# A change to a kernel

A Trainium2 kernel in Tile. Each change is traced through the code before it is run; then its result is given, and at the end why.

## The inputs

From the reference program:

~~~python
D_MODEL = 1024
BATCH = 1
SEQ = 512
DEPTH = 1
CTX_LEN = 256
GRID_W = 64
HY_WIDTH = 512
HY_BANDS = 16
HY_EMB = 2 * HY_BANDS + 1
HY_FILTER_ORDER = 64
HY_DECAY_TARGET = 1e-2
HY_DECAY_SHORT = 0.3
HY_DECAY_LONG = 1.5
RW_HEADS = 8
RW_HEAD = 64
RW_WIDTH = RW_HEADS * RW_HEAD
LORA_W = 64
LORA_A = 64
LORA_G = 128
RW_LN_EPS = 64e-5
SCAN_DIRECTIONS = (False, True)
HY_COLS = 3 * HY_WIDTH
RW_COLS = 3 * RW_WIDTH + LORA_W + LORA_A + LORA_G
GATE_COLS = 2 * D_MODEL
IN_COLS = HY_COLS + RW_COLS + GATE_COLS
RW_SPLITS = (RW_WIDTH, 2 * RW_WIDTH, 3 * RW_WIDTH, 3 * RW_WIDTH + LORA_W, 3 * RW_WIDTH + LORA_W + LORA_A)
STATE_LO = RW_WIDTH
STATE_HI = 3 * RW_WIDTH + LORA_W + LORA_A
N_EXPERTS = 16
D_EXPERT = 2048
EC_CAPACITY = 2
NORM_EPS = 1e-6
DEPTH_2 = 2
CHUNK = 64
N_MIXERS = 2
N_HEADS = 16
HEAD_DIM = D_MODEL // N_HEADS
IDX_HEADS = 8
IDX_DIM = 64
TOPK_MAX = 256
Q_BLOCK = 128
ROPE_THETA = 10000.0
SSM_GROUP = 16
N_GROUPS = D_MODEL // SSM_GROUP
SSM_STATE = 64
def setup_inputs(seed=0):
    out = dict(first_inputs(seed))
    for name, value in second_inputs(seed + 1).items():
        if name != "x":
            out[name + "_2"] = value
    return out
def setup_inputs(seed=0):
    import zlib
    import numpy as np
    out = dict(_drawn_inputs(seed))
    spreads = {}
    factors = {'hy_ffn_b1': 3.422,
     'hy_freq': 3.239,
     'rw_ln_b': 3.473,
     'norm_mix_2': 8.0,
     'norm_ffn_2': 6.951,
     'attn_q_gain_2': 8.0,
     'attn_k_gain_2': 8.0,
     'ssm_a_re_2': 64.0,
     'ssm_a_im_2': 39.192,
     'ssm_log_dt_2': 47.376,
     'ssm_b_re_2': 51.28,
     'ssm_b_im_2': 53.08,
     'ssm_c_re_2': 51.896,
     'ssm_c_im_2': 56.672,
     'ffn_conv_b_2': 7.473}
    for name, (base, spread) in spreads.items():
        noise = np.random.default_rng([zlib.crc32(name.encode()), seed]).standard_normal(out[name].shape)
        drawn = base * np.exp(spread * noise) if base else spread * noise
        out[name] = jnp.asarray(drawn.astype(out[name].dtype))
    for name, factor in factors.items():
        out[name] = (out[name] * factor).astype(out[name].dtype)
    return out
~~~

## The kernel

This version passes the check below. Parts that the changes do not touch are left out, as marked.

~~~python
import math
from contextlib import ExitStack
from itertools import chain, cycle, islice
import numpy as np
import concourse.bacc as bacc
import concourse.bass as bass
import concourse.tile as tile
from concourse import mybir
from concourse.bass_utils import run_bass_kernel_spmd
F32 = mybir.dt.float32
BF16 = mybir.dt.bfloat16
F32R = mybir.dt.float32r
# ... lines 13 to 15 left out
OP = mybir.AluOpType
AX = mybir.AxisListType
PSUM = bass.MemoryType.PSUM
T, TC, D, P = 512, 256, 1024, 128
# ... lines 20 to 22 left out
CH = 64
NCH = NS // CH
# ... lines 25 to 29 left out
def ap(v, off, dims):
    return bass.AP(tensor=v.tensor, offset=v.offset + off, ap=[list(v.ap[0])] + [list(d) for d in dims])
COLS = {}
def _cols(inp):
    parts, at = [], 0
# ... lines 35 to 50 left out
def _consts():
    f8 = np.float64
    out = {}
    t = np.arange(T, dtype=f8)[:, None]
    f = np.arange(T, dtype=f8)[None, :]
    ang = 2 * np.pi * ((t * f) % 1024) / 1024
    cosm, sinm = np.cos(ang), np.sin(ang)
    sinm[:, 0] = np.where(np.arange(T) % 2 == 0, 1.0, -1.0)
# ... lines 59 to 63 left out
    out["k_idft"] = inv.astype(np.float32)
    tl = np.linspace(0.0, 1.0, T, dtype=np.float32)[:, None]
    av = (np.float32(2.0 * math.pi / T) * np.arange(T, dtype=np.float32))[:, None]
    bands = np.linspace(1e-4, 15, 16, dtype=np.float32)
    ba = bands * av
    feat = np.concatenate([tl, np.cos(ba), -np.sin(ba)], -1)
    out["k_feat"] = np.ascontiguousarray(feat.T.astype(np.float32))
    deltas = np.abs(np.linspace(math.log(1e-2) / 1.5, math.log(1e-2) / 0.3, 512, dtype=np.float32))
    dec = np.exp(-tl * deltas).astype(np.float32).reshape(TT, P, 512).transpose(1, 0, 2)
    out["k_dec"] = dec
    i = np.arange(P)
    h = i // 64
    misc = {}
# ... lines 77 to 83 stand in the diff
    misc["inv"] = np.repeat((10000.0 ** (-np.arange(32, dtype=f8) / 32))[None, :], P, 0)
    misc["eye16"] = (i[:, None] % 16 == np.arange(16)[None, :]) * 1.0
    misc["iota"] = np.repeat(np.arange(T)[None, :], P, 0) * 1.0
    misc["tcol"] = np.arange(TT)[None, :] * P + i[:, None] * 1.0
    misc["reset"] = np.repeat((np.arange(T) % CH != 0)[None, :], P, 0) * 1.0
    at, arr = 0, []
    for n, a in misc.items():
        MISC[n] = (at, a.shape[1])
        at += a.shape[1]
        arr.append(a)
    out["k_misc"] = np.concatenate(arr, 1).astype(np.float32)
    return out
MISC = {}
def prep(inp, moe=True):
    g = {k: np.asarray(v) for k, v in inp.items()}
    o = dict(_consts())
# ... lines 100 to 153 left out
class K:
    def __init__(self, tc, I, O, dbg=()):
        self.tc, self.nc, self.I, self.O, self.dbg = tc, tc.nc, I, O, dbg
        self.top = ExitStack()
        self.flip = 0
    def pool(self, es, name, bufs=1, space=None, side=None):
# ... lines 160 to 162 left out
        return es.enter_context(self.tc.tile_pool(name=name, bufs=bufs, **kw))
# ... lines 164 to 166 left out
    def start(self):
        nc, I = self.nc, self.I
        es = self.top
        self.per = self.pool(es, "per")
# ... lines 171 to 175 left out
        self.misc = self.per.tile([P, I["k_misc"].shape[1]], F32, name="misc")
        nc.sync.dma_start(self.misc, I["k_misc"])
        self.ident = self.m("ident")
# ... lines 179 to 187 left out
    def m(self, n):
        a, w = MISC[n]
        return self.misc[:, a:a + w]
# ... lines 191 to 193 left out
    def psum(self, tag="mm", bufs=2, shape=(P, 512), name=None):
        return self.ps.tile(list(shape), F32, name=name or tag, tag=tag, bufs=bufs)
# ... lines 196 to 200 left out
        self.ps = self.pool(self.pes, f"ps{self.pid}", space=PSUM)
# ... lines 202 to 208 left out
    def split(self, x, pool, tag, bufs=1, hi=None):
# ... lines 210 to 238 left out
        mm(ps, a[0], b[0], start=start, stop=False)
        mm(ps, a[0], b[1], start=False, stop=False)
        mm(ps, a[1], b[0], start=False, stop=stop)
# ... lines 242 to 246 left out
        nc.scalar.activation(th, cv, AF.Tanh, scale=0.5)
# ... lines 248 to 253 left out
        ps = self.psum("ch", 2)
# ... lines 255 to 265 left out
    def to_cols(self, R, dst, bias, row=0):
        nc = self.nc
        ps = self.psum("tr", 2)
# ... lines 269 to 273 left out
    def mod_cols(self, src, which, dst, bias, pool, gate=None, post=None, tags=("wa",)):
        nc = self.nc
        V = nc.vector
# ... lines 277 to 293 left out
        ps = self.psum(self.mtag, 2)
        for j in range(16):
            nc.tensor.matmul(ps[:, j:j + 1], acc[:, P * j:P * j + P], self.m("ones"), start=True, stop=True,
                             skip_group_check=True)
# ... lines 298 to 319 left out
        for _ in islice(self.bg, n):
            pass
    def spread(self, row, dst):
        self.nc.scalar.dma_start(dst, bass.AP(tensor=row.tensor, offset=row.offset, ap=[[0, P], [1, D]]))
# ... lines 324 to 334 left out
    def ada(self, l, pool):
        V = self.nc.vector
        mod = self.ada_c[l]
        A = pool.tile([P, 2, KD], F32, name=f"adaA{l}")
        V.scalar_tensor_tensor(A[:, 0], mod[:, 8:16], 1.0, self.col("norm_mix_2", KD * l, KD), op0=OP.add, op1=OP.mult)
        return dict(A=A, B=(mod[:, 0:8], mod[:, 24:32]), l=l)
# ... lines 341 to 358 left out
    def norm_T(self, src, n, A, B, dst, pool, tag, lo=None, evac=None, hkw=dict(bufs=4), tags=("tr",)):
# ... lines 360 to 369 left out
        for k0 in range(0, KD, m):
            ps = [self.psum(tags[k % len(tags)], 2) for k in range(k0, k0 + m)]
            for i in range(n):
                for k in range(k0, k0 + m):
                    nc.tensor.matmul(ps[k - k0][:, P * i:P * i + P], src[:, i, P * k:P * k + P], dg[i], start=True, stop=True,
                                     skip_group_check=True)
# ... lines 376 to 401 left out
    def first(self):
        nc, tc, I = self.nc, self.tc, self.I
        per = self.per
# ... lines 405 to 414 left out
        with ExitStack() as es:
# ... lines 416 to 420 left out
            with ExitStack() as hes:
                hp = self.pool(hes, "hp")
                with ExitStack() as es2:
# ... lines 424 to 439 left out
                    self.norm_T(x, TT, A1, lat[:, 0:8], self.hT[0], w2, "x", lo=self.hT[1], hkw=dict(tag="hx"))
# ... lines 441 to 451 left out
    def hy_out(self):
        nc, I = self.nc, self.I
        for c in range(KD):
# ... lines 455 to 459 left out
            o = self.rw["wk"].tile([P, T], F32, name="hyo")
            nc.scalar.activation(o, ps, AF.Copy)
            nc.gpsimd.dma_start(self.mhd[c], o)
    def fill(self, pool):
        nc, I = self.nc, self.I
        for w_, dst in (("wgh", self.mhd), ("wgr", self.grd)):
            for c in range(KD):
                ps = self.psum("sm", 1)
                self.h_mm(ps, I[w_][c], "wf", self.nwf, nc.gpsimd)
                g = self.rw["wk"].tile([P, T], F32, name="hyo")
                nc.scalar.activation(g, ps, AF.Tanh, scale=0.5)
                nc.gpsimd.tensor_scalar(g, g, 0.5, 0.5, op0=OP.mult, op1=OP.add)
                if w_ == "wgh":
                    h = self.rw["wk"].tile([P, T], F32, name="hyi")
                    nc.gpsimd.dma_start(h, self.mhd[c])
                    nc.gpsimd.tensor_tensor(g, g, h, op=OP.mult)
                nc.gpsimd.dma_start(dst[c], g)
    def skip(self, moe):
        xp = self.xp = self.pool(self.top, "xp", side="right")
# ... lines 479 to 487 left out
        with ExitStack() as es:
            w1 = self.pool(es, "w1")
            self.silu_vec(w1)
            self.mtag = "tr"
# ... lines 492 to 514 left out
        ps = self.psum("mm", self.nmm)
# ... lines 516 to 525 left out
    def taps(self, out, ps, n, mid, prev, nxt, bias=0.0):
        nc = self.nc
        nc.scalar.activation(out, ps, AF.Identity, scale=mid, bias=bias)
        nc.vector.scalar_tensor_tensor(out[:, 1:n], ps[:, 0:n - 1], prev, out[:, 1:n], op0=OP.mult, op1=OP.add)
        nc.vector.scalar_tensor_tensor(out[:, 0:n - 1], ps[:, 1:n], nxt, out[:, 0:n - 1], op0=OP.mult, op1=OP.add)
    mtag = "ch"
    nmm, nwi, nwf, wit = 2, None, 6, "w"
    def rwkv(self):
        nc, I = self.nc, self.I
        V, G = nc.vector, nc.gpsimd
        es = ExitStack()
        self.nwi, self.wit = 5, "wi"
        with es:
            cst = self.pool(es, "rwc")
            wk = self.pool(es, "rwk")
            wupa = cst.tile([P, 2, 512], F32, name="wupa")
            nc.scalar.dma_start(wupa[0:64], I["wup"])
            nc.scalar.dma_start(wupa[64:128], I["aup"])
            mid = cst.tile([P, 14], F32, name="mumid")
            mu0, mu1 = self.col("rw_mu", 0, 14), self.col("rw_mu", 14, 14)
            V.tensor_tensor(mid, mu0, mu1, op=OP.add)
            V.tensor_scalar(mid, mid, -1.0, 1.0, op0=OP.mult, op1=OP.add)
            h = cst.tile([P, 2, 8], F32, name="halfb")
            V.tensor_scalar(h[:, 0], self.col("rw_w0", 0, 8), 0.5, None, op0=OP.mult)
            V.tensor_scalar(h[:, 1], self.col("rw_a0", 0, 8), 0.5, None, op0=OP.mult)
# ... lines 551 to 563 stand in the diff
            nc.scalar.activation(LL[0:64], LL[0:64], AF.Tanh)
            B = [dict(cts=(2 * i, 2 * i + 1), n=TC, LL=LLc) for i in range(2)] + [dict(cts=(i,), n=T, LL=LL) for i in range(4)]
            self.rw_start(B[0])
            self.rw_gram(B[0])
            for i in range(len(B) + 1):
                if i < len(B):
                    self.rw_inverse(B[i])
                if i:
                    self.rw_chain(B[i - 1])
                if i and B[i - 1]["out"]:
                    self.rw_end(B[i - 1])
                if i < len(B):
                    self.rw_blocks(B[i])
# ... lines 577 to 584 left out
            self.dump("d_S0", S0)
    def mix(self, i, ps, out):
        mid, mu0, mu1 = self.rw["mid"], self.col("rw_mu", 0, 14), self.col("rw_mu", 14, 14)
        self.taps(out, ps, out.shape[1], mid[:, i:i + 1], mu0[:, i:i + 1], mu1[:, i:i + 1])
    def rw_gate(self):
        nc, wk = self.nc, self.rw["wk"]
        sg = wk.tile([P, T], F32, name="hyi")
        self.mix(13, self.win_mm(25), sg)
        nc.scalar.activation(sg, sg, AF.Tanh, scale=0.5)
        nc.gpsimd.tensor_scalar(sg, sg, 0.5, 0.5, op0=OP.mult, op1=OP.add)
        gup = self.wslot("gup", 512, "wf", self.nwf)
        nc.sync.dma_start(gup, self.I["gup"])
        for ct in range(4):
            pg = self.psum("sm", 1)
            nc.tensor.matmul(pg, gup[:, P * ct:P * ct + P], sg, start=True, stop=True)
            g = wk.tile([P, T], F32, name="hyo")
            nc.scalar.activation(g, pg, AF.Copy)
            nc.gpsimd.dma_start(self.rgd[:, ct], g)
    def rw_end(self, b):
        nc = self.nc
# ... lines 605 to 612 stand in the diff
        V.tensor_tensor(yr, yr, pr, op=OP.mult)
        V.tensor_scalar(yr, yr, self.col("rw_ln_g", ct), self.col("rw_ln_b", ct), op0=OP.mult, op1=OP.add)
        if ct == 3:
            V.tensor_tensor(self.yl, yr, kms, op=OP.add)
        else:
            G.tensor_tensor(yr, yr, kms, op=OP.add)
            nc.gpsimd.dma_start(self.yrd[:, ct], yr)
    def head_rstd(self, sq, n, scale, eps, wk, tag, ring, bufs=2, floor=False):
        nc = self.nc
        m = n // P
        pn = self.psum(ring, bufs)
        for i in range(m):
            nc.tensor.matmul(pn[:, 2 * i:2 * i + 2], sq[:, P * i:P * i + P], self.m("ind2"), start=True,
                             stop=True, skip_group_check=True)
# ... lines 627 to 629 left out
        else:
            nc.vector.tensor_scalar(rn, pn[:, :2 * m], scale, eps, op0=OP.mult, op1=OP.add)
        nc.gpsimd.tensor_tensor(rn, rn, self.mhalf[:, :2 * m], op=OP.pow)
        pt = self.psum(ring, bufs)
        nc.tensor.transpose(pt[:2 * m, :P], rn, self.ident)
        rt = wk.tile([2 * m, P], F32, name="rt" + tag)
        nc.vector.tensor_copy(rt, pt[:2 * m, :P])
        pr = self.psum(ring, bufs)
        for i in range(m):
            for h in range(2):
                nc.tensor.matmul(pr[64 * h:64 * h + 64, P * i:P * i + P],
                                 self.ident[:2 * m, 2 * i + h:2 * i + h + 1].to_broadcast([2 * m, 64]), rt,
                                 start=True, stop=True, skip_group_check=True)
        return pr[:, :n]
    def rw_page(self, name, tag, w=1024):
        return self.rw["wk"].tile([P, w], F32, name=name, tag=tag)
    def rw_start(self, b):
        nc, C = self.nc, self.rw
        V, G = nc.vector, nc.gpsimd
        n, wk, LL, page = b["n"], C["wk"], b["LL"], self.rw_page
        out = b["out"] = n == T
        npr, nch = n // P, n // CH
        for nm, w, m in (("k", 16, 4), ("v", 20, 8)) + ((("r", 12, 0),) if out else ()):
            b[nm] = wk.tile([P, T], F32, name="z" + nm, bufs=1 if nm == "r" else 2)
            for i, ct in enumerate(b["cts"]):
                self.mix(m + ct, self.win_mm(w + ct, not out), b[nm][:, n * i:n * i + n])
        kk = wk.tile([P, T], F32, name="kk")
        for i, ct in enumerate(b["cts"]):
            nc.scalar.activation(kk[:, n * i:n * i + n], b["k"][:, n * i:n * i + n], AF.Copy, scale=self.col("rw_k_k", ct))
        sq = page("ksq", "q3", T)
        nc.scalar.activation(sq, kk, AF.Square)
        pr = self.head_rstd(sq, T, 1.0, 1e-24, wk, "k", "mm", floor=True)
        V.tensor_tensor(kk, kk, pr, op=OP.mult)
        if out:
            b["kms"] = wk.tile([P, T], F32, name="kms", bufs=3)
            b["y"] = wk.tile([P, T], F32, name="yr")
        chains = b["chains"] = []
        for i, ct in enumerate(b["cts"]):
            z = {nm: b[nm][:, n * i:n * i + n] for nm in ("k", "v", "r") if nm in b}
            z["kk"] = kk[:, n * i:n * i + n]
            chains += [dict(z, ct=ct, d=d) for d in range(2)]
        for j, c in enumerate(chains):
# ... lines 672 to 674 left out
            c["ch"] = slice(o // CH, o // CH + nch)
            c["pr"] = slice(npr * j, npr * j + npr)
        PC = b["PC"] = wk.tile([P, 16], F32, name="PC", bufs=2)
        BK = b["BK"] = self.w1.tile([P, 8, 256], F32, name="BK", tag="h8", bufs=2)
        AR = b["AR"] = wk.tile([P, 8, 256], F32, name="AR", bufs=2)
        E0 = -0.5 * math.exp(-0.5)
        for h in range(2):
            cs = chains[h * len(chains) // 2:(h + 1) * len(chains) // 2]
            th, ta = page("th", "q0", T), page("ta", "q1", T)
            for c in cs:
                for j, dst in enumerate((th, ta)):
                    rows = slice(64 * j, 64 * j + 64)
                    ps = self.psum("mm", 2)
                    nc.tensor.matmul(ps[:, :n], C["wupa"][rows, c["d"], P * c["ct"]:P * c["ct"] + P], LL[rows, :n],
                                     start=True, stop=True)
                    nc.scalar.activation(dst[:, c["sl"]], ps[:, c["na"]], AF.Tanh, scale=0.5,
                                         bias=C["halfb"][:, j, 4 * c["d"] + c["ct"]:4 * c["d"] + c["ct"] + 1])
            nc.scalar.activation(th, th, AF.Copy, scale=E0, bias=E0)
            V.tensor_tensor_scan(th, self.m("reset"), th, 0.0, op0=OP.mult, op1=OP.add)
            EN = th.rearrange("p (c t) -> p c t", t=CH)
            E = page("E", "q2", 520).rearrange("p (c t) -> p c t", t=CH + 1)
            last = EN[:, :, CH - 1:CH]
            V.tensor_tensor(E[:, :, 1:], EN, last.to_broadcast([P, 8, CH]), op=OP.subtract)
            V.tensor_scalar(E[:, :, 0:1], last, -1.0, None, op0=OP.mult)
            nc.scalar.activation(PC[:, 8 * h:8 * h + 8, None], last, AF.Exp)
            nc.scalar.activation(EN, E[:, :, 1:], AF.Exp, scale=-1.0)
            nc.scalar.activation(E, E, AF.Exp)
            km = b["kms"] if out and h == 0 else page("km", "q3", T)
            for c in cs:
                s, na, ct = c["sl"], c["na"], c["ct"]
                nc.scalar.activation(km[:, s], ta[:, s], AF.Identity, scale=C["ka"][:, 0, ct:ct + 1], bias=C["ka"][:, 1, ct:ct + 1])
                G.tensor_tensor(km[:, s], km[:, s], c["k"][:, na], op=OP.mult)
# ... lines 707 to 709 left out
            G.tensor_tensor(ap(BK[:, 4 * h:4 * h + 4], 0, [[256, 4], [192, 2], [1, 64]]),
                            km.rearrange("p (n c t) -> p n c t", t=64, c=2),
                            EN.rearrange("p (n c) t -> p n c t", c=2), op=OP.mult)
            for c in cs:
                Ec = E[:, c["ch"]]
                V.tensor_tensor(ap(AR[:, c["pr"]], 64, [[256, npr], [-64, 2], [1, 64]]),
                                c["kk"][:, c["na"]].rearrange("p (n c t) -> p n c t", t=64, c=2),
                                Ec[:, :, 0:64].rearrange("p (n c) t -> p n c t", c=2), op=OP.mult)
                if out:
                    V.tensor_tensor(ap(AR[:, c["pr"]], 192, [[256, npr], [-64, 2], [1, 64]]),
                                    c["r"][:, c["na"]].rearrange("p (n c t) -> p n c t", t=64, c=2),
                                    Ec[:, :, 1:65].rearrange("p (n c) t -> p n c t", c=2), op=OP.mult)
        if out:
            G.tensor_tensor(b["kms"], b["kms"], km[:, ::-1], op=OP.add)
        if out:
            ct, kms = b["cts"][0], b["kms"]
            V.scalar_tensor_tensor(kms, kms, self.col("rw_r_k", ct), b["r"], op0=OP.mult, op1=OP.mult)
            ps = self.psum("tr", 2)
            nc.tensor.matmul(ps, self.m("bd1"), kms, start=True, stop=True)
            V.tensor_tensor(kms, ps, b["v"], op=OP.mult)
    def rw_gram(self, b):
        nc, out = self.nc, b["out"]
        g = b["GA"] = self.rw["wk"].tile([P, 2, 2, 8, CH], F32, name="GA", bufs=1)
        gs = [g]
        if out:
            b["GR"] = self.w1.tile([P, 2, 2, 8, CH], F32, name="GR", tag="y8", bufs=2)
            gs.append(b["GR"])
        m = len(gs)
        def mask(r, rs, dims):
            return ap(self.m("gmask")[rs], CH * r, dims)
        nch = 8 // m
        for c0 in range(0, 16, nch):
            pg = [self.psum("tr", 2) for _ in range(2)]
            for c in range(c0, c0 + nch):
                p, i = c % 2, c // 2
                for hh in range(2):
                    hs = slice(64 * hh, 64 * hh + 64)
                    nc.tensor.matmul(pg[hh][:, CH * m * (c - c0):CH * m * (c - c0 + 1)], b["BK"][hs, i, P * p:P * p + P],
                                     ap(b["AR"][hs, i], 64 * (1 - p), [[P, m], [1, CH]]), start=True, stop=True,
                                     skip_group_check=True)
            for hh in range(2):
                for r in range(m):
                    for rs, o, st in ((slice(0, P), 0, 1024),) if r else ((slice(0, 64), 1024, -1024), (slice(64, P), 0, 1024)):
                        dst = ap(gs[r][rs], o + 512 * hh + CH * (c0 // 2), [[CH, nch // 2], [st, 2], [1, CH]])
                        src = ap(pg[hh][rs], CH * r, [[2 * CH * m, nch // 2], [CH * m, 2], [1, CH]])
                        if hh:
                            nc.vector.tensor_tensor(dst, src, mask(r, rs, [[0, nch // 2], [0, 2], [1, CH]]), op=OP.mult)
                        else:
                            nc.scalar.activation(dst, src, AF.Copy)
# ... lines 759 to 761 left out
        nc.gpsimd.tensor_tensor(h, h, mask(0, slice(0, P), [[0, 8], [1, CH]]), op=OP.mult)
        if out:
            h = ap(b["GR"], 0, [[1024, 2], [CH, 8], [1, CH]])
            nc.gpsimd.tensor_tensor(h, h, mask(1, slice(0, P), [[0, 2], [0, 8], [1, CH]]), op=OP.mult)
    def rw_inverse(self, b):
        nc, page = self.nc, self.rw_page
        V, G = nc.vector, nc.gpsimd
        GA = b["GA"]
        L = page("L", "i0").rearrange("p (t s) -> p t s", s=32)
        V.transpose(L, ap(GA, 0, [[1, 32], [32, 2], [CH, 16]]))
        Xi = page("Xi", "i1").rearrange("p (t s) -> p t s", s=32)
        G.memset(Xi, 0.0)
        G.memset(ap(Xi, 0, [[33, 32]]), 1.0)
        tmp = page("Xt", "i2", 256)
        for s in range(31):
            m, k = 31 - s, s + 1
            o = tmp[:, :m * k].rearrange("p (t s) -> p t s", s=k)
            V.tensor_tensor(o, L[:, s + 1:, s:s + 1].to_broadcast([P, m, k]), Xi[:, s:s + 1, :k].to_broadcast([P, m, k]), op=OP.mult)
            V.tensor_tensor(Xi[:, s + 1:, :k], Xi[:, s + 1:, :k], o, op=OP.add)
        b["Xi"] = Xi
    def rw_blocks(self, b):
        nc, page = self.nc, self.rw_page
        V, G = nc.vector, nc.gpsimd
        wk, GA, Xi = self.rw["wk"], b["GA"], b["Xi"]
        TTt = b["TTt"] = wk.tile([P, 16, 64], F32, name="TTt", bufs=1)
        X1 = page("X1", "i0").rearrange("p (u s) -> p u s", s=32)
        V.transpose(ap(X1, 0, [[1, 32], [32, 32]]), ap(Xi, 0, [[1, 32], [32, 32]]))
        V.transpose(ap(TTt, 0, [[1, 32], [32, 2], [64, 16]]), Xi)
        for q in (1, 3):
            G.memset(TTt[32 * q:32 * q + 32, :, 0:32], 0.0)
        FT = page("FT", "i1", T).rearrange("p (u t) -> p u t", t=32)
        pf = self.psum("ch", 2)
        for u in range(16):
            for q in (0, 2):
                qs = slice(32 * q, 32 * q + 32)
                nc.tensor.matmul(pf[32 * q + 32:32 * q + 64, 32 * u:32 * u + 32], GA[qs, 0, u // 8, u % 8, 32:64],
                                 X1[qs, u], start=True, stop=True, skip_group_check=True, tile_position=(32 * q, 32 * q + 32))
        for q in (1, 3):
            nc.scalar.activation(FT[32 * q:32 * q + 32], pf[32 * q:32 * q + 32], AF.Copy)
        po = self.psum("ch", 2)
        for u in range(16):
            for q in (1, 3):
                qs = slice(32 * q, 32 * q + 32)
                nc.tensor.matmul(po[32 * q - 32:32 * q, 32 * u:32 * u + 32], FT[qs, u], TTt[qs, u, 32:64],
                                 start=True, stop=True, skip_group_check=True, tile_position=(32 * q, 32 * q - 32))
        for q in (0, 2):
            nc.scalar.activation(TTt[32 * q:32 * q + 32, :, 32:64], po[32 * q:32 * q + 32].rearrange("p (u t) -> p u t", t=32), AF.Copy)
    def rw_rows(self, b):
        nc, ident = self.nc, self.ident
        wk, chains, GA = self.rw["wk"], b["chains"], b["GA"]
        npr = b["n"] // P
        BK = b["BK"]
        vs = self.rw_page("vs", "vs", T)
        rev = [c for c in chains if c["d"]]
# ... lines 816 to 824 stand in the diff
                c = chains[i // npr]
                v = c["vs" if c["d"] else "v"][:, P * (i % npr):P * (i % npr) + P]
                nc.tensor.transpose(ps[:, P * x:P * x + P], v, ident)
            pv = ps.rearrange("p (n c) -> p n c", c=P)
            for x, g in enumerate(gg):
                UV = wk.tile([P, 2, 2, P], F32, name="UV", bufs=4)
                nc.scalar.activation(UV[0:64, :, 0], pv[0:64, 2 * x:2 * x + 2], AF.Copy)
# ... lines 832 to 837 stand in the diff
                    nc.tensor.transpose(ps[:, P * c:P * c + P], BK[:, g + c // 2, P * (c % 2):P * (c % 2) + P], ident)
                t = wk.tile([P, 2, 2, P], F32, name="BKt", bufs=4)
                nc.scalar.activation(t.rearrange("p a b c -> p (a b c)"), ps, AF.Copy)
                for y in range(2):
                    b["BKt"][g + y] = t[:, y]
            ps = self.psum("ch", 2)
            for x, i in enumerate(pairs):
                for p in range(2):
                    vr = slice(64 * p, 64 * p + 64)
                    us = slice(64 * (1 - p), 64 * (1 - p) + 64)
                    for hh in range(2):
# ... lines 849 to 923 stand in the diff
        a = wk.tile([n, T], F32, name="sa", bufs=2)
        nc.scalar.activation(a, ps, AF.Identity, scale=freq, bias=bias)
        self.sin_reduce(a, wk, [n, T], tile_tag="ft")
        nc.scalar.activation(a, a, AF.Sin)
        return a
    def sin_reduce(self, a, wk, shape, tag="", tile_tag=None):
        nc = self.nc
        q = wk.tile(shape, F32, name="sq" + tag, tag=tile_tag or "sq" + tag)
        c1 = 6.28125
        c2 = float(np.array(int(np.float32(TWO_PI - c1).view(np.int32)) & ~0xFFF, np.int32).view(np.float32))
        c3 = TWO_PI - c1 - c2
        nc.vector.tensor_scalar(q, a, 1.0 / TWO_PI, MAGIC, op0=OP.mult, op1=OP.add)
        nc.vector.tensor_scalar(q, q, MAGIC, None, op0=OP.subtract)
# ... lines 937 to 948 left out
    def hyena_filter(self, hp):
        nc, I = self.nc, self.I
# ... lines 951 to 955 left out
        with es:
# ... lines 957 to 983 left out
            for t in range(TT):
                for j, f in enumerate((f0, f1)):
# ... lines 986 to 997 left out
            for c in range(4):
                for t in range(TT):
                    nc.tensor.matmul(pl[:, c:c + 1], ab[:, t, P * c:P * c + P], self.m("ones"),
                                     start=(t == 0), stop=(t == TT - 1), skip_group_check=True)
            nc.vector.reciprocal(self.iL1, pl[:, 0:4])
            yield
            for f in range(4):
                for src, off, dst in ((f0, 0, self.SA), (f1, 512, self.SB)):
# ... lines 1006 to 1008 left out
                    nc.scalar.activation(dst[:, f], ps, AF.Copy)
# ... lines 1010 to 1014 left out
            nc.scalar.activation(self.SC[0:1], ps[0:1], AF.Copy)
    def hyena(self, hp):
        nc, I = self.nc, self.I
        es = ExitStack()
        with es:
# ... lines 1020 to 1044 left out
            for f in range(4):
                pr = self.psum("mm", 2)
# ... lines 1047 to 1080 left out
    def mix_out(self):
        nc, I = self.nc, self.I
        V, G = nc.vector, nc.gpsimd
# ... lines 1084 to 1090 left out
        with ExitStack() as es:
# ... lines 1092 to 1095 left out
            yr, rg = (self.xn[:, 2 * i:2 * i + 2].rearrange("p t (a c) -> p (t a) c", a=2) for i in range(2))
# ... lines 1097 to 1160 left out
        V = nc.vector
# ... lines 1162 to 1209 left out
        ps = self.psum("sm", 1)
# ... lines 1211 to 1216 left out
        V = nc.vector
# ... lines 1218 to 1235 left out
        V = nc.vector
# ... lines 1237 to 1256 left out
        V, lg, row = self.nc.vector, self.lg, self.row
# ... lines 1258 to 1278 left out
        V.tensor_reduce(self.rank[e], cnt, axis=AX.X, op=OP.add)
    def route_end(self):
        nc = self.nc
        V = nc.vector
# ... lines 1283 to 1341 left out
    def moe(self):
        nc, I = self.nc, self.I
        NJ = NEXP // 2
        with self.mes:
            with ExitStack() as es:
# ... lines 1347 to 1349 left out
                nxt = next(g0)
# ... lines 1351 to 1363 left out
                def gated(hs, hT, fb):
# ... lines 1365 to 1367 left out
                    pv = pt.rearrange("p (i h s) -> p i h s", i=4, h=2)
# ... lines 1369 to 1372 left out
                def combine(j, G, ye):
                    for t in range(TT):
                        for n in range(2):
                            pc = self.psum("sm", 1)
# ... lines 1377 to 1389 left out
                for j in range(NJ):
# ... lines 1391 to 1399 left out
                    for e in range(2):
# ... lines 1401 to 1404 left out
                        for fb in range(4):
                            ps = self.psum("mm", 2)
                            for kq in range(4):
# ... lines 1408 to 1414 left out
                                if kq == 0:
                                    run()
                                    if e:
                                        nxt = next(gat, None) or nxt
# ... lines 1419 to 1422 left out
                            hs = wk.tile([P, 512], F32, name="hs")
                            nc.scalar.activation(hs, ps, AF.Copy)
                            pend = hs, hT, fb
                        if e == 0 and j == 0:
                            G = wk.tile([P, T], F32, name="Gt", bufs=1)
# ... lines 1428 to 1435 left out
                    py = [self.psum("ch", 2) for _ in range(2)]
# ... lines 1437 to 1456 left out
                    if j == 0:
# ... lines 1458 to 1471 left out
                        if "D" in self.dbg:
                            mid = self.pool(es, "mid", side="right")
# ... lines 1474 to 1479 left out
                    if j:
                        G = wk.tile([P, T], F32, name="Gt", bufs=1)
# ... lines 1482 to 1486 left out
                for t in range(TT):
                    for n in range(2):
                        pc = sums[t, n] if t < 3 else self.moe_sum("ch", acc, t, n)
                        nc.tensor.matmul(pc, G[:, P * t:P * t + P], ye[:, 512 * n:512 * n + 512], start=False, stop=True,
                                         skip_group_check=True)
# ... lines 1492 to 1503 left out
        ps = self.psum(tag, {"sm": 1, "pp": 1}.get(tag, 2))
        self.nc.tensor.matmul(ps, self.ident, acc[:, t, 512 * n:512 * n + 512], start=True, stop=False, skip_group_check=True)
        return ps
    def add_gated(self, t, h, ps, gate, wk, norm=True, tags=("gy0", "gy1")):
# ... lines 1508 to 1512 left out
        nc, I = self.nc, self.I
# ... lines 1514 to 1554 left out
        w = wk.tile([P, 8, 2, 32], F32, name="rw", bufs=2)[:, :n]
# ... lines 1556 to 1559 left out
    def attention(self, M):
        nc, I = self.nc, self.I
        V, ident = nc.vector, self.ident
        with ExitStack() as es:
# ... lines 1564 to 1571 left out
            with ExitStack() as e2:
                ap_ = self.pool(e2, "ap")
                tabs = self.rope_tables(ap_)
                hh = ap_.tile([P, KD, T], F32R, name="hh")
# ... lines 1576 to 1618 left out
                def select(qb):
                    S = P * (qb + 1)
# ... lines 1621 to 1626 left out
                    for h in range(8):
                        hs = slice(64 * (h % 2), 64 * (h % 2) + 64)
# ... lines 1629 to 1645 left out
                def heads(dst, c0, tab):
# ... lines 1647 to 1676 left out
            for p in range(8):
                self.tick(2)
                PT = [wk.tile([P, 1664], F32, name=f"PT{i}") for i in range(2)]
                for qb in range(TT):
                    S = P * (qb + 1)
                    for i in range(2):
                        hs = slice(64 * i, 64 * i + 64)
# ... lines 1684 to 1686 left out
                        st = wk.tile([P, 2], F32, name=f"sst{i}")
# ... lines 1688 to 1697 left out
                for j in range(TT):
                    for i in range(2):
                        hs = slice(64 * i, 64 * i + 64)
# ... lines 1701 to 1717 left out
    def ffn(self, l, M, bg=False):
        nc, I = self.nc, self.I
        V = nc.vector
        self.ada_ffn(M)
        with ExitStack() as es:
# ... lines 1723 to 1727 left out
            hh = fx.tile([P, KD, T], F32R, name="hh")
# ... lines 1729 to 1739 left out
            for a in range(2):
                for i in range(11):
# ... lines 1742 to 1749 left out
                    pv = [self.psum("mm", 2) for _ in range(2)]
# ... lines 1751 to 1795 left out
    def cmul(self, E, wk, outr, outi, s, x, shape):
        n = shape[1] * shape[2] * shape[3]
        t = "v" if E is self.nc.vector else "g"
        sr, si = (v.to_broadcast(shape) for v in s)
# ... lines 1800 to 1814 left out
    def s5_prep(self, wk):
        nc, I = self.nc, self.I
        NPR, NQ = 32, 4
        V, G = nc.vector, nc.gpsimd
# ... lines 1819 to 1829 left out
        rw = wk.tile([P, 3, NPR], F32, name="rho")
        rho = rw[:, 0]
        nc.scalar.activation(dt, a[:, 2], AF.Exp)
        V.tensor_tensor(dec, are, dt, op=OP.mult)
        nc.scalar.activation(rho, dec, AF.Exp, scale=8.0)
        nc.scalar.activation(dec, dec, AF.Exp)
        V.tensor_tensor(th, aim, dt, op=OP.mult)
# ... lines 1837 to 1842 left out
        nc.scalar.activation(cn, th, AF.Sin, scale=-1.0, bias=hp)
# ... lines 1844 to 1857 left out
        pk = wk.tile([P, 2, 8, NPR], F32, name="pk")
# ... lines 1859 to 1868 left out
        V.tensor_tensor(den, are, are, op=OP.mult)
        V.tensor_tensor(t1, aim, aim, op=OP.mult)
        V.tensor_tensor(den, den, t1, op=OP.add)
# ... lines 1872 to 1875 left out
        V.tensor_tensor(t1, nr, are, op=OP.mult)
        V.tensor_tensor(t2, ni, aim, op=OP.mult)
        V.tensor_tensor(cre, t1, t2, op=OP.add)
        V.tensor_tensor(cre, cre, den, op=OP.mult)
        V.tensor_tensor(t1, ni, are, op=OP.mult)
        V.tensor_tensor(t2, nr, aim, op=OP.mult)
        V.tensor_tensor(cim, t1, t2, op=OP.subtract)
        V.tensor_tensor(cim, cim, den, op=OP.mult)
# ... lines 1884 to 1907 left out
        def products(q, CA, W, bd):
            for r in range(2):
# ... lines 1910 to 1912 left out
                st = wk.tile([P, 512], F32, name="sst", bufs=2)
# ... lines 1914 to 1917 left out
            for i in range(NQ):
                for r in range(2):
                    nc.tensor.matmul(ps[32 * i:32 * i + 32, :P], bd[:, r, i].rearrange("p g c -> p (g c)"),
                                     CA[:, r, i, :, 0:8].rearrange("p c j -> p j c"), start=(r == 0), stop=(r == 1),
                                     skip_group_check=True)
# ... lines 1923 to 1931 left out
    def s5_read(self, wk):
        nc, G = self.nc, self.nc.gpsimd
# ... lines 1934 to 1989 left out
    def s5(self, M):
        nc, I = self.nc, self.I
        V, G = nc.vector, nc.gpsimd
# ... lines 1993 to 1995 left out
        with ExitStack() as es, self.s5e:
            op, sp, dk = self.pool(es, "s5o", bufs=2), self.s5a, self.sdk
# ... lines 1998 to 2008 left out
            with ExitStack() as e3:
                nk = self.pool(e3, "sn")
                def chunks(q, ps, A, B):
                    hj = nk.tile([P, 8, NC8], F32, name="hj", bufs=8)
                    o, i = hj.rearrange("p j n -> p n j"), ps.rearrange("p (n j) -> p n j", j=8)
                    if q % 2:
                        V.tensor_scalar(o, i, A, B, op0=OP.mult, op1=OP.add)
                    else:
                        nc.scalar.activation(o, i, AF.Identity, scale=A, bias=B)
                    d = self.s5u[q]
                    nc.sync.dma_start(d, hj.rearrange("p j n -> p (j n)"))
                    nc.sync.dma_start(U8[:, 8 * q:8 * q + 8], bass.AP(tensor=d.tensor, offset=d.offset, ap=turn))
                self.norm_T(self.X, TT, M["A"][:, 0], M["B"][0], None, nk, "s", evac=chunks, tags=("mm", "sm"))
            kp = self.pool(es, "s5k")
            hh = kp.tile([P, KD, T], F32R, name="hh")
# ... lines 2024 to 2026 left out
            def state(q):
                if 0 < q <= 4:
                    self.s5_load(q + 3, None, sp.tile([P, 2, 4, P], F32, name="s5i"), sp.tile([P, 2, 4, P], F32, name="s5c"),
                                 sp.tile([P, 2, 256], F32, name="s5r", bufs=4))
# ... lines 2031 to 2044 left out
                C, S = (tab[:, i] for i in range(2))
# ... lines 2046 to 2115 left out
def body(tc, I, O, dbg="ABC"):
# ... lines 2117 to 2152 left out
    I = {n: nc.dram_tensor(names[n], a.shape, mybir.dt.from_np(a.dtype), kind="ExternalInput").ap()
         for n, a in arrays.items()}
# ... lines 2155 to 2160 left out
~~~

## The check

Each version is built for the chip and then run in the instruction-level simulator with its race detector on. The run must end, and the outputs must be finite and agree with the reference within bounds. A version can fail by a data race, a semaphore race, a deadlock, NaN or inf, wrong values, a read of memory that it has not written, or a refusal by the build. The simulator fills memory that was never written with NaN and refuses most reads of bytes that still belong to an earlier tile. Tile gives a tile its slot at its first write; tiles of one tag take their slots in the order in which the code first writes them, while other ready work may be reordered; a deadlock over slots is found when the kernel is built. The race detector takes semaphore waits and drains, with what follows from them, as order. Queue order serves between TensorE's matmuls and transposes, except in the row-tile case below; on another engine it does not order a compute instruction's write after an earlier compute instruction's read, whatever the distance. It also counts as data races, when nothing orders them, two engines on one PSUM bank and 32-partition quadrant, reads included; two matmuls from different row tiles of one tiling mode into one bank and quadrant; and two Pool instructions in which different Q7 cores both read or both write the same 16 partitions, the cores being counted from each operand's start partition. A wait on an engine's compute instruction covers its earlier compute instructions. Most reads of SBUF or PSUM bytes last written under another tensor's name are refused, padding included.

## Change 1, to the kernel above

~~~diff
--- before.py
+++ after.py
@@ -77,7 +77,7 @@
     misc["ident"] = np.eye(P)
     misc["ones"] = np.ones((P, 1))
     misc["bd1"] = (h[:, None] == h[None, :]) * 1.0
-    misc["bd64"] = (h[:, None] == h[None, :]) / 64.0
+    misc["eye64"] = (i[:, None] % 64 == np.arange(64)[None, :]) * 1.0
     misc["ind2"] = (h[:, None] == np.arange(2)[None, :]) * 1.0
     s, q = i % 64, i[None, :] % 64
     misc["gmask"] = np.where(i[None, :] < 64, s[:, None] < q, s[:, None] <= q) * 1.0
@@ -551,13 +551,10 @@
             ka = cst.tile([P, 2, 4], F32, name="ka")
             V.tensor_scalar(ka[:, 0], self.col("rw_k_a", 0, 4), 0.5, None, op0=OP.mult)
             V.tensor_scalar(ka[:, 1], self.col("rw_k_a", 0, 4), -0.5, 1.0, op0=OP.mult, op1=OP.add)
-            S0 = cst.tile([P, 8, P], F32, name="S0")
-            SP = cst.tile([P, 8, P], F32, name="SP")
-            G.memset(S0, 0.0)
-            G.memset(SP, 0.0)
+            S0 = cst.tile([P, 8, CH], F32, name="S0")
             LLc = cst.tile([P, TC], F32, name="LLc")
             LL = cst.tile([P, T], F32, name="LL")
-            self.rw = dict(wupa=wupa, halfb=h, ka=ka, S0=S0, SP=SP, wk=wk, mid=mid)
+            self.rw = dict(wupa=wupa, halfb=h, ka=ka, S0=S0, wk=wk, mid=mid)
             self.mix(12, self.win_mm(24, True), LLc)
             self.mix(12, self.win_mm(24), LL)
             nc.scalar.activation(LLc[0:64], LLc[0:64], AF.Tanh)
@@ -605,8 +602,8 @@
         V, G = nc.vector, nc.gpsimd
         ct, kms, yr = b["cts"][0], b["kms"], b["y"]
         pm = self.psum("pp", 1)
-        nc.tensor.matmul(pm, self.m("bd64"), yr, start=True, stop=True)
-        V.tensor_tensor(yr, yr, pm, op=OP.subtract)
+        nc.tensor.matmul(pm, self.m("bd1"), yr, start=True, stop=True)
+        V.scalar_tensor_tensor(yr, pm, -1.0 / 64, yr, op0=OP.mult, op1=OP.add)
         sq = self.rw["wk"].tile([P, T], F32, name="ysq", tag="vs")
         nc.scalar.activation(sq, yr, AF.Square)
         pr = self.head_rstd(sq, T, 1.0 / 64, 64e-5, self.rw["wk"], "y", "pp", 1)
@@ -816,9 +813,10 @@
         for x, c in enumerate(rev):
             c["vs"] = vs[:, b["n"] * x:b["n"] * x + b["n"]]
             nc.gpsimd.tensor_copy(c["vs"], c["v"][:, c["na"]])
-        b["BKt"], b["UV"], b["GV"] = {}, {}, {}
+        b["BKt"], b["UV"] = {}, {}
+        TA = wk.tile([P, 8, 2, CH], F32, name="TA", bufs=1)
         groups = ((0, 4), (2, 6)) if b["out"] else ((0, 2), (4, 6))
-        for gg in groups:
+        for z, gg in enumerate(groups):
             pairs = [g + i for g in gg for i in range(2)]
             ps = self.psum("ch", 2)
             for x, i in enumerate(pairs):
@@ -832,6 +830,11 @@
                 nc.scalar.activation(UV[64:128, :, 1], pv[64:128, 2 * x:2 * x + 2], AF.Copy)
                 for y in range(2):
                     b["UV"][g + y] = UV[:, y]
+            AG = self.rw_page("AG", f"i{z}").rearrange("p (n h x c) -> p n h x c", n=4, h=2, x=2)
+            ps = self.psum("ch", 2)
+            for x, i in enumerate(pairs):
+                nc.tensor.transpose(ps[:, P * x:P * x + P], b["AR"][:, i, 0:P], ident)
+            nc.scalar.activation(AG[:, :, :, 0], ps.rearrange("p (n h c) -> p n h c", n=4, h=2), AF.Copy)
             for g in gg:
                 ps = self.psum("ch", 2)
                 for c in range(4):
@@ -849,75 +852,98 @@
                         o = P * x + 64 * hh
                         nc.tensor.matmul(ps[us, o:o + 64], GA[vr, 1, hh, i], b["UV"][i][vr, p, 64 * hh:64 * hh + 64],
                                          start=True, stop=True, skip_group_check=True, tile_position=(vr.start, us.start))
-            GV = wk.tile([P, 4, P], F32, name="GV", bufs=2)
-            nc.scalar.activation(GV, ps.rearrange("p (n c) -> p n c", c=P), AF.Copy)
-            for x, i in enumerate(pairs):
-                b["GV"][i] = GV[:, x]
+            nc.scalar.activation(AG[:, :, :, 1], ps.rearrange("p (n h c) -> p n h c", n=4, h=2), AF.Copy)
+            for g in range(2):
+                ps = self.psum("tr", 2)
+                for x in (2 * g, 2 * g + 1):
+                    for hh in range(2):
+                        for p in range(2):
+                            us = slice(64 * (1 - p), 64 * (1 - p) + 64)
+                            o = 256 * (x - 2 * g) + P * hh
+                            nc.tensor.matmul(ps[us, o:o + P], b["TTt"][us, 8 * hh + pairs[x]], AG[us, x, hh].rearrange("p x c -> p (x c)"),
+                                             start=True, stop=True, skip_group_check=True)
+                i = pairs[2 * g]
+                pv = ps.rearrange("p (n h x c) -> p n h x c", n=2, h=2, x=2)
+                nc.scalar.activation(TA[:, i:i + 2], pv[:, :, :, 0], AF.Copy)
+                for p in range(2):
+                    us = slice(64 * (1 - p), 64 * (1 - p) + 64)
+                    nc.scalar.activation(ap(b["UV"][i][us], P * p, [[2 * P, 2], [CH, 2], [1, CH]]), pv[us, :, :, 1], AF.Copy)
+        self.rw_ops(b, TA)
+    def rw_ops(self, b, TA):
+        nc, C = self.nc, self.rw
+        V = nc.vector
+        BKt, UV, PC, out = (b[x] for x in ("BKt", "UV", "PC", "out"))
+        MT = b["MT"] = C["wk"].tile([P, 2, 8, CH], F32, name="MT", bufs=1)
+        SP = b["SP"] = C["wk"].tile([P, 16, CH], F32, name="SP", bufs=1)
+        heads = [slice(64 * h, 64 * h + 64) for h in range(2)]
+        def by_a(tag, right):
+            pp = [self.psum(tag, 2) for _ in range(2)]
+            for i in range(8):
+                for p in range(2):
+                    us = heads[1 - p]
+                    for hh, hs in enumerate(heads):
+                        nc.tensor.matmul(pp[p][hs, CH * i:CH * i + CH], TA[us, i, hh], right(us, p, hh, i), start=True, stop=True,
+                                         skip_group_check=True, tile_position=(us.start, hs.start))
+            return [x.rearrange("p (n c) -> p n c", c=CH) for x in pp]
+        for p, ps in enumerate(by_a("ch", lambda us, p, hh, i: BKt[i][us, p, heads[hh]])):
+            V.tensor_tensor(MT[:, p], ps, self.m("eye64")[:, None, :].to_broadcast([P, 8, CH]), op=OP.add)
+        m, n = (1, 8) if out else (2, 4)
+        for z in range(2):
+            ps = self.psum("tr", 2)
+            for x in range(8):
+                i, p = 4 * z + x // 2, x % 2
+                for hs in heads:
+                    nc.tensor.matmul(ps[hs, CH * x:CH * x + CH], BKt[i][:, p, hs], UV[i][:, p, hs], start=True, stop=True,
+                                     skip_group_check=True)
+            pv, sp = (x.rearrange("p (a k c) -> p a k c", a=m, c=CH) for x in (ps, SP[:, 8 * z:8 * z + 8].rearrange("p k c -> p (k c)")))
+            V.tensor_tensor(sp[:, :, 1:], pv[:, :, :n - 1], ap(PC, 8 * z + 1, [[n, m], [1, n - 1], [0, CH]]), op=OP.mult)
+            if not out:
+                V.tensor_copy(sp[:, :, 0:1], pv[:, :, 3:4])
+        if out:
+            for p, ps in enumerate(by_a("ch", lambda us, p, hh, i: b["GR"][us, p, hh, i])):
+                r = b["AR"][:, :, P + CH * (1 - p):P + CH * (2 - p)]
+                V.tensor_tensor(r, r, ps, op=OP.add)
     def rw_chain(self, b):
         nc, C = self.nc, self.rw
         V, G = nc.vector, nc.gpsimd
-        wk, chains, out = C["wk"], b["chains"], b["out"]
-        AR, UV, GV, TTt, BKt, PC = (b[x] for x in ("AR", "UV", "GV", "TTt", "BKt", "PC"))
+        chains, out = b["chains"], b["out"]
+        AR, UV, MT, SP, PC = (b[x] for x in ("AR", "UV", "MT", "SP", "PC"))
         npr, nch = b["n"] // P, b["n"] // CH
         S0 = C["S0"]
+        heads = [slice(64 * h, 64 * h + 64) for h in range(2)]
+        pc = self.psum("ch", 2)
         nring = 8 // len(chains)
-        pch = [self.psum("ch", 2) for _ in range(2)]
-        for k in range(nch):
-            if out and k % 4 == 0:
-                py = self.psum("pp", 1)
+        if out:
             for j, c in enumerate(chains):
-                i, p = npr * j + k // 2, k % 2
+                G.tensor_scalar(SP[:, nch * j], S0[:, 4 * c["d"] + c["ct"]], PC[:, nch * j:nch * j + 1], None, op0=OP.mult)
+        for k in range(0 if out else 1, nch - 1 if out else nch):
+            for j, c in enumerate(chains):
                 cu = nch * j + k
-                us = slice(64 * (1 - p), 64 * (1 - p) + 64)
-                si = 4 * c["d"] + c["ct"]
-                pc = pch[j % 2][:, P * (j // 2):P * (j // 2) + P]
-                sp = C["SP"][:, nring * j + k % nring]
-                if out and k == 0:
-                    G.tensor_scalar(sp, S0[:, si], PC[:, cu:cu + 1], None, op0=OP.mult)
-                first = not out and k == 0
-                if first:
-                    x = GV[i]
+                o = CH * (nring * j + k % nring)
+                for hs in heads:
+                    nc.tensor.matmul(pc[hs, o:o + CH], MT[hs, cu % 2, cu // 2], SP[hs, cu], start=True, stop=True, skip_group_check=True)
+                q = pc[:, o:o + CH]
+                if k == nch - 1:
+                    V.tensor_tensor(S0[:, 4 * c["d"] + c["ct"]], q, SP[:, nch * j], op=OP.add)
                 else:
-                    nc.tensor.matmul(pc[us], ap(AR[:, i], 64 * (1 - p), [[1, 64]]), sp, start=True, stop=True,
-                                     skip_group_check=True)
-                    x = wk.tile([P, P], F32, name="xch", bufs=2)
-                    V.tensor_tensor(x[us], pc[us], GV[i][us], op=OP.add)
-                for hh in range(2):
-                    nc.tensor.matmul(pc[us, 64 * hh:64 * hh + 64], TTt[us, 8 * hh + i], x[us, 64 * hh:64 * hh + 64],
-                                     start=True, stop=True, skip_group_check=True)
-                nc.scalar.activation(UV[i][us, p], pc[us], AF.Copy)
-                end = k == nch - 1
-                if not (end and out):
-                    nxt = 1.0 if end else PC[:, cu + 1:cu + 2]
-                    if not first:
-                        spn = wk.tile([P, P], F32, name="spn", bufs=2)
-                        nc.scalar.activation(spn, sp, AF.Copy, scale=nxt)
-                    dst = S0[:, si] if end else C["SP"][:, nring * j + (k + 1) % nring]
-                    for hh in range(2):
-                        hs = slice(64 * hh, 64 * hh + 64)
-                        nc.tensor.matmul(pc[hs, hs], BKt[i][:, p, hs], UV[i][:, p, hs], start=True, stop=True,
-                                         skip_group_check=True)
-                    for hh in range(2):
-                        hs = slice(64 * hh, 64 * hh + 64)
-                        nx = nxt if end else nxt[hs]
-                        if first:
-                            V.tensor_scalar(dst[hs, hs], pc[hs, hs], nx, None, op0=OP.mult)
-                        else:
-                            V.scalar_tensor_tensor(dst[hs, hs], pc[hs, hs], nx, spn[hs, hs], op0=OP.mult, op1=OP.add)
-                if out:
-                    st, o0 = (1, 0) if c["d"] == 0 else (-1, 63)
-                    r = k if c["d"] == 0 else 7 - k
-                    o = slice(64 * r, 64 * r + 64)
-                    nc.tensor.matmul(py[:, o], sp, ap(AR[:, i], P + 64 * (1 - p) + o0, [[st, 64]]), start=True, stop=False,
-                                     skip_group_check=True)
-                    for hh in range(2):
-                        hs = slice(64 * hh, 64 * hh + 64)
-                        nc.tensor.matmul(py[hs, o], UV[i][:, p, hs], ap(b["GR"][:, p, hh, i], o0, [[st, 64]]), start=False,
-                                         stop=True, skip_group_check=True)
-            if out and k == 3:
-                nc.scalar.activation(b["y"], py, AF.Copy)
-            if out and k == 7:
-                V.tensor_tensor(b["y"], b["y"], py, op=OP.add)
+                    V.scalar_tensor_tensor(SP[:, cu + 1], q, PC[:, cu + 1:cu + 2], SP[:, cu + 1], op0=OP.mult, op1=OP.add)
+        if not out:
+            return
+        py = self.psum("pp", 1)
+        for r in range(nch):
+            o = slice(64 * r, 64 * r + 64)
+            for j, c in enumerate(chains):
+                d = c["d"]
+                k = nch - 1 - r if d else r
+                i, p, cu = npr * j + k // 2, k % 2, nch * j + k
+                st, o0 = (-1, 63) if d else (1, 0)
+                for hs in heads:
+                    nc.tensor.matmul(py[hs, o], SP[hs, cu], ap(AR[hs, i], P + 64 * (1 - p) + o0, [[st, 64]]), start=j == 0,
+                                     stop=False, skip_group_check=True)
+                for hh, hs in enumerate(heads):
+                    nc.tensor.matmul(py[hs, o], UV[i][:, p, hs], ap(b["GR"][:, p, hh, i], o0, [[st, 64]]), start=False,
+                                     stop=j == 1, skip_group_check=True)
+        nc.scalar.activation(b["y"], py, AF.Copy)
     def sin_of(self, ps, freq, bias, wk):
         nc = self.nc
         n = ps.shape[0]
~~~

### Trace

**1. The diff, hunk by hunk.**
- `_consts`: `bd64` [P,128] becomes `eye64` [P,64] in `misc`.
- `rwkv`: `S0` shrinks from [P,8,128] to [P,8,64], `SP` leaves `cst`, and both memsets go.
- `rw_end`: the mean uses `bd1`, with -1/64 folded into a `scalar_tensor_tensor` from PSUM "pp".
- `rw_rows`: `GV` goes. `TA` (wk, 1 buffer) and `AG` (tags i0, i1) are new, with transposes in "ch", `TTt` products in "tr", and writes into `TA` and `UV`.
- `rw_ops`: new. It uses `MT` and `SP` (wk, 1 buffer each) and PSUM "ch" and "tr", and updates the r half of `AR` in place.
- `rw_chain`: one "ch" bank `pc`, one "pp" bank `py`; `xch` and `spn` go.

**2. Constants.** `i[:, None] % 64 == arange(64)` gives [128,64]. `MISC` takes the width from the array and `start` sizes the tile by `k_misc.shape[1]`. In `rw_end`, `bd1` sums the 64 rows of a head, so `pm*(-1/64)+yr` is the old subtraction. It has one PSUM input and one SBUF input, which VectorE may take. The only printed use of `bd64` was the replaced one.

**3. Is `S0` read before it is written, now that the memset is gone?** B[0] and B[1] have cts (0,1) and (2,3), each with d=0,1. At k=3 each chain writes `S0[:, 4*d+ct]` over all 128 partitions, which covers indices 0..7. Blocks B[2..5] read them later. The writes are complete.

**4. Space.** Added in bytes per partition: `TA` 4096, `MT` 4096, `SP` 4096, total 12288. Removed: `S0` 2048, the old `SP` 4096, `GV` 2×2048, `xch` 2×512, `spn` 2×512, total 12288. `misc` falls by 256. `AG` has 1024 elements, the existing size of i0 (`L`, `X1`) and i1 (`Xi`). PSUM keeps its tags and buffer counts. Nothing grows.

**5. `AG` slots.** `X1` on i0 and `FT` on i1 are last read in `rw_blocks`. No `rw_rows` call is printed before or within the printed loop part, which ends with `rw_blocks(B[i])`; its call is in the omitted lines. `UV` has four buffers and one block fills four, so `rw_rows(B[i])` has to follow `rw_chain(B[i-1])`. With the call after blocks, `AG` follows `X1` and `FT`, and the next `L` and `Xi` follow `AG`. `TTt` is written in blocks before `rw_rows` needs it. `MT` and `SP` of B[i-1] end in its chain, before `rw_ops(B[i])`. No slot cycle appears.

**6. `AG` contents.** The old product used `AR` columns 64(1-p).. as stationary and landed on `us`. Transposing `AR[:, i, 0:P]` puts column 64(1-p)+t on that same partition. PSUM column 128x+64h+c matches "(n h c)" with n=4. `AG[:, :, :, 1]` takes the G·V product from the same layout. `AG[us, x, hh]` is [64,2,64] and contiguous, so the merge is legal. Both halves of the G·V bank are written because p=0 fills 64:128 and p=1 fills 0:64.

**7. `TTt` products.** The output is `ps[us, o:o+128]` with o=256(x-2g)+128hh; for x=3, g=1, hh=1 that is 384..511, the end of the bank. Row tile 0 writes partitions 0:64 and row tile 64 writes 64:128, so no quadrant sees two row tiles. `TA[:, i:i+2]` takes [P,2,2,64]. For `UV`, pairs i and i+1 are y=0,1 of one tile, with step 256. Offset 128p selects p and step 64 selects the head. U for p=0 lands on 64:128 and V was on 0:64, so the whole of `UV` is written before the full-height reads.

**8. `by_a`.** p=0 uses rows 64:128 into `pp[0]`; p=1 uses rows 0:64 into `pp[1]`. Could two row tiles share a bank and quadrant? Each bank receives exactly one row tile, for both column halves. Two "ch" tiles fit the two slots. `MT[b,a]=sum_u TA[u,b]·B[u,a]+eye` is the right stationary form of I + BᵀTA. Its first index is the channel on `hs`, so `MT[hs, p, i]` is per head.

**9. `SP` seeds.** x=0..7 gives i=4z+x//2, p=x%2, hence cu=8z+x. For output blocks n=8 and slots 8z+1..8z+7 get PC[cu+1]·BᵀUV[cu]. For context blocks n=4, z=1: PC indices 9..11 and 13..15 go to slots 9..11 and 13..15, and the k=3 product goes to slots 8 and 12. In output blocks chunk 7 of the bank is written and unused. The VectorE read follows it in the same bank, and Tile serialises two engines on one bank, so it cannot collide. Slots 0 and 8 are filled by Pool from `S0` in the chain before their first read.

**10. Recurrence.** Old: next = PC·(sp + Bᵀ(V,U)), with U=T(A·sp+GV). New: PC·M·sp plus the seed, the same algebra. Context, first trip k=1: `SP[1]` holds PC·BᵀUV[0], right because the initial state is zero. At k=2 `SP[3]` is updated. At k=3 `S0`=M·`SP[3]`+slot 0, without decay, as the old nxt of 1.0. Output: k=0..6 update slots 1..7 and `S0` is not rewritten. `pc` columns: output 64(4j+k%4), highest 448; context 64(2j+k%2), highest 448. Both stay in the bank. Reuse of a column range is a tracked dependency.

**11. r update.** y = spᵀr + UᵀG + VᵀG with U=TA·sp+U0, so r gains TAᵀG, and `UV` now holds U0. `AR` columns P+64(1-p).. are exactly those the chain reads. `GR` was already computed from the old r in `rw_gram`. The `AG` transposes read only columns 0:P. Context blocks skip this, so their missing `GR` and r half are untouched.

**12. `py` bits.** The Trainium skill's PSUM page says the first flag clears a whole bank × quadrant and keeps data. For r=0: starts on both heads (j=0), U/V additions, then j=1 without start. At r=3 the start clears bits of finished columns only; r=7 is the same. No sum is open elsewhere in that bank. With d=1, k=7-r and step -1 from 63 reproduce the old reversal. Is the mix of 64-row and 128-row matmuls a row-tile conflict? Into quadrants 0:64 the only 64-row tile is row 0, and into 64:128 only row 64. The 128-row ones are another mode, so the stated condition of two row tiles of one mode is not met. The "pp" tile is read by the copy to `y` before `rw_end` takes its own.

**13. Range.** A can reach about e^39 and B about e^-39; M columns may be large but meet sp already scaled by PC. This is near 1e17, well inside fp32. The reassociation scales columns and adds no new large cancellation visible here.

**14. Operands.** Pool reads only SBUF (`S0`, `PC`). Every VectorE instruction has at most one PSUM input, and outputs are fp32. The new rearranges and broadcasts match their shapes, including m=1.

**15. Weighing.** No fault was found. The riskiest new access is the mixed accumulation in `py`; it closes with `start=j == 0` and with `SP[hs, cu]` writing `py[hs, o]`, one row tile per quadrant. Residual risk is rounding in M and the omitted call order. The forecast is that the version passes.

Verdict before the run: it passes the check (chance of passing: 82 in 100).

### Result

The version passed the check. It also gave the right result on a Trainium2 chip.

## Why change 1 passed

A near version failed with a data race:

~~~text
PsumBankConflict: PSUM bank conflict (core 0): PE WRITE(ch_1819) and the earlier PE WRITE(ch_1819) both use PSUM bank 5, partitions 0-31, and nothing orders them: the earlier instruction is PE instruction #896 and engine PE is only synchronized with PE instructions through #887. PSUM collision: two Tensor Engine matmuls from different row tiles (stationary operands at SBUF partitions 64 and 0, tiling mode 64x64) write the same PSUM bank quadrant (partitions 0-63 and 0-63) without ordering. The PE array runs different row tiles of one tiling mode concurrently; on trn2 this is NRT error 1004 (PSUM_COLLISION) at 4 or more fp32 columns per matmul and silently wrong sums at 1-2 columns.
[cut]
~~~

From that version to this one (the hunks that bear on the fault; 3 others are left out):

~~~diff
--- before.py
+++ after.py
@@ -855,59 +854,54 @@
                                          start=True, stop=True, skip_group_check=True, tile_position=(vr.start, us.start))
             nc.scalar.activation(AG[:, :, :, 1], ps.rearrange("p (n h c) -> p n h c", n=4, h=2), AF.Copy)
-            self.rw_ops(b, z, gg, pairs, AG)
-    def rw_ops(self, b, z, gg, pairs, AG):
+            for g in range(2):
+                ps = self.psum("tr", 2)
+                for x in (2 * g, 2 * g + 1):
+                    for hh in range(2):
+                        for p in range(2):
+                            us = slice(64 * (1 - p), 64 * (1 - p) + 64)
+                            o = 256 * (x - 2 * g) + P * hh
+                            nc.tensor.matmul(ps[us, o:o + P], b["TTt"][us, 8 * hh + pairs[x]], AG[us, x, hh].rearrange("p x c -> p (x c)"),
+                                             start=True, stop=True, skip_group_check=True)
+                i = pairs[2 * g]
+                pv = ps.rearrange("p (n h x c) -> p n h x c", n=2, h=2, x=2)
+                nc.scalar.activation(TA[:, i:i + 2], pv[:, :, :, 0], AF.Copy)
+                for p in range(2):
+                    us = slice(64 * (1 - p), 64 * (1 - p) + 64)
+                    nc.scalar.activation(ap(b["UV"][i][us], P * p, [[2 * P, 2], [CH, 2], [1, CH]]), pv[us, :, :, 1], AF.Copy)
+        self.rw_ops(b, TA)
+    def rw_ops(self, b, TA):
         nc, C = self.nc, self.rw
         V = nc.vector
-        TTt, BKt, UV, PC, MT, SP, out = (b[x] for x in ("TTt", "BKt", "UV", "PC", "MT", "SP", "out"))
-        TA = C["wk"].tile([P, 4, 2, CH], F32, name="TA", bufs=2)
+        BKt, UV, PC, out = (b[x] for x in ("BKt", "UV", "PC", "out"))
+        MT = b["MT"] = C["wk"].tile([P, 2, 8, CH], F32, name="MT", bufs=1)
+        SP = b["SP"] = C["wk"].tile([P, 16, CH], F32, name="SP", bufs=1)
         heads = [slice(64 * h, 64 * h + 64) for h in range(2)]
-        for g in range(2):
+        def by_a(tag, right):
+            pp = [self.psum(tag, 2) for _ in range(2)]
+            for i in range(8):
+                for p in range(2):
+                    us = heads[1 - p]
+                    for hh, hs in enumerate(heads):
+                        nc.tensor.matmul(pp[p][hs, CH * i:CH * i + CH], TA[us, i, hh], right(us, p, hh, i), start=True, stop=True,
+                                         skip_group_check=True, tile_position=(us.start, hs.start))
+            return [x.rearrange("p (n c) -> p n c", c=CH) for x in pp]
+        for p, ps in enumerate(by_a("ch", lambda us, p, hh, i: BKt[i][us, p, heads[hh]])):
+            V.tensor_tensor(MT[:, p], ps, self.m("eye64")[:, None, :].to_broadcast([P, 8, CH]), op=OP.add)
+        m, n = (1, 8) if out else (2, 4)
+        for z in range(2):
             ps = self.psum("tr", 2)
-            for x in (2 * g, 2 * g + 1):
-                for hh in range(2):
-                    for p in range(2):
-                        us = heads[1 - p]
-                        o = 256 * (x - 2 * g) + P * hh
-                        nc.tensor.matmul(ps[us, o:o + P], TTt[us, 8 * hh + pairs[x]], AG[us, x, hh].rearrange("p x c -> p (x c)"),
-                                         start=True, stop=True, skip_group_check=True)
-            pv = ps.rearrange("p (n h x c) -> p n h x c", n=2, h=2, x=2)
-            nc.scalar.activation(TA[:, 2 * g:2 * g + 2], pv[:, :, :, 0], AF.Copy)
-            for p in range(2):
-                us = heads[1 - p]
-                u = UV[pairs[2 * g]]
-                nc.scalar.activation(ap(u[us], P * p, [[2 * P, 2], [CH, 2], [1, CH]]), pv[us, :, :, 1], AF.Copy)
-        def chunks(t, first, n):
-            return ap(t, CH * (first + (4 if out else 8) * z), [[CH * (8 if out else 4), 2], [CH, n], [1, CH]])
-        pm, pk = self.psum("ch", 2), self.psum("ch", 2)
-        pr = self.psum("tr", 2) if out else None
-        for x, i in enumerate(pairs):
-            for p in range(2):
-                us, o = heads[1 - p], CH * (2 * x + p)
-                for hh, hs in enumerate(heads):
-                    nc.tensor.matmul(pm[hs, o:o + CH], TA[us, x, hh], BKt[i][us, p, hs], start=True, stop=True,
-                                     skip_group_check=True, tile_position=(us.start, hs.start))
-        pv = pm.rearrange("p (a k c) -> p a k c", a=2, c=CH)
-        V.tensor_tensor(chunks(MT, 0, 4), pv, ap(self.m("eye64"), 0, [[0, 2], [0, 4], [1, CH]]), op=OP.add)
-        for x, i in enumerate(pairs):
-            for p in range(2):
-                o = CH * (2 * x + p)
-                for hh, hs in enumerate(heads):
-                    nc.tensor.matmul(pk[hs, o:o + CH], BKt[i][:, p, hs], UV[i][:, p, hs], start=True, stop=True,
+            for x in range(8):
+                i, p = 4 * z + x // 2, x % 2
+                for hs in heads:
+                    nc.tensor.matmul(ps[hs, CH * x:CH * x + CH], BKt[i][:, p, hs], UV[i][:, p, hs], start=True, stop=True,
                                      skip_group_check=True)
-        pv = pk.rearrange("p (a k c) -> p a k c", a=2, c=CH)
-        n = 4 if out and z == 0 else 3
-        f = 1 + (4 if out else 8) * z
-        V.tensor_tensor(chunks(SP, 1, n), pv[:, :, :n], ap(PC, f, [[8 if out else 4, 2], [1, n], [0, CH]]), op=OP.mult)
-        if not out:
-            V.tensor_copy(chunks(SP, 0, 1), pv[:, :, 3:4])
-        else:
-            for x, i in enumerate(pairs):
-                for p in range(2):
-                    us, o = heads[1 - p], P * x + CH * (1 - p)
-                    for hh, hs in enumerate(heads):
-                        nc.tensor.matmul(pr[hs, o:o + CH], TA[us, x, hh], b["GR"][us, p, hh, i], start=True, stop=True,
-                                         skip_group_check=True, tile_position=(us.start, hs.start))
-            r = ap(b["AR"], 256 * pairs[0] + P, [[1024, 2], [256, 2], [1, P]])
-            V.tensor_tensor(r, r, pr.rearrange("p (a n c) -> p a n c", a=2, n=2), op=OP.add)
+            pv, sp = (x.rearrange("p (a k c) -> p a k c", a=m, c=CH) for x in (ps, SP[:, 8 * z:8 * z + 8].rearrange("p k c -> p (k c)")))
+            V.tensor_tensor(sp[:, :, 1:], pv[:, :, :n - 1], ap(PC, 8 * z + 1, [[n, m], [1, n - 1], [0, CH]]), op=OP.mult)
+            if not out:
+                V.tensor_copy(sp[:, :, 0:1], pv[:, :, 3:4])
+        if out:
+            for p, ps in enumerate(by_a("ch", lambda us, p, hh, i: b["GR"][us, p, hh, i])):
+                r = b["AR"][:, :, P + CH * (1 - p):P + CH * (2 - p)]
+                V.tensor_tensor(r, r, ps, op=OP.add)
     def rw_chain(self, b):
         nc, C = self.nc, self.rw
~~~

The easiest place to break was the pair of products contracted over `us = heads[1 - p]`, where p=0 uses SBUF partitions 64:128 and p=1 uses 0:64. Both write both output halves `hs`. In the passing version `by_a` takes `pp = [self.psum(tag, 2) for _ in range(2)]` and writes `pp[p][hs, ...]`, so each bank receives a single row tile. `MT` is `[P, 2, 8, CH]`, so that each bank feeds `MT[:, p]`, and r is updated by one `V.tensor_tensor(r, r, ps, op=OP.add)` per p.

The near version wrote `pm[hs, o:o + CH]` with `o = CH * (2 * x + p)`: both p values went into one bank, on the same quadrants and in different columns. Its `pr[hs, o:o + CH]` did the same. The message names two TensorE writes to one "ch" tile, stationary operands at partitions 64 and 0, tiling mode 64x64, both on partitions 0-63. That fits `pm`, which is the likely source: `pr` is tagged "tr", and `pk` has the full 128 rows as stationary. The deciding rule is in the message, the check and the Trainium skill's PSUM page: row tiles of one mode must not write one bank and quadrant without ordering; different columns do not help.

The trace in hindsight. The forecast was right. Step 8 decided it: "Each bank receives exactly one row tile". Steps 7 and 12 closed the same risk for the `TTt` products and for `py`.

Step 5 reaches a true order by a weak reason in "`UV` has four buffers and one block fills four, so `rw_rows(B[i])` has to follow `rw_chain(B[i-1])`". Each group makes one `UV` per g in gg, 2 groups × 2 = 4, so the count is right, but the new chain of a context block does not read `UV`, so the argument does not hold for those blocks. The order follows from printed lines: `rw_rows` reads `b["TTt"]`, which `rw_blocks(B[i])` sets, and the loop calls that after `rw_chain(B[i - 1])`.

Step 13's "about e^39" follows from the code: with `E0 = -0.5 * math.exp(-0.5)` as scale and bias of a tanh, one step decays by at most 0.607 in the exponent, and 64 steps by 38.8, which gives a factor near 1e17. The sizes of the values multiplied by it have no printed bound. The pass settles the simulator's values and slot order, and the reported chip run settles the result there.

To carry over: when 64-row matmuls are batched into a shared PSUM tile, list for each bank and quadrant the start partitions of the stationary operands; where two row tiles of one mode would write the same bank and quadrant with nothing to order them, give each a bank or quadrant of its own, since separate columns do not keep them apart.
